# The Pool queue's spacing between loop-counted semaphore waits and the expert-row gathers

A Trainium2 kernel in raw Bass, reviewed for correctness before it was run.

## The reference

~~~python
import jax, jax.numpy as jnp
from jax import lax
import numpy as np
D_MODEL = 1024
BATCH = 1
SEQ = 512
DEPTH = 1
HEAD_DIM = D_MODEL // 16
N_FOX_HEADS = 4
N_DIL_HEADS = 4
N_CONV_GROUPS = 4
N_POOL_GROUPS = 4
D_FOX = N_FOX_HEADS * HEAD_DIM
D_DIL = N_DIL_HEADS * HEAD_DIM
D_CONV = N_CONV_GROUPS * HEAD_DIM
D_POOL = N_POOL_GROUPS * HEAD_DIM
D_MIX = D_FOX + D_DIL + D_CONV + D_POOL
POOL_GROUP = D_POOL // N_POOL_GROUPS
IN_SIZES = (D_FOX, D_FOX, D_FOX, D_DIL, D_DIL, D_DIL, D_CONV, D_CONV, D_CONV, D_POOL, N_FOX_HEADS)
D_IN = sum(IN_SIZES)
Q_BLOCK = 128
DILATION_PATTERNS = ((128, 1), (512, 4), (2048, 16))
CONV_WIDTH = 3
POOL_WINDOWS = (2, 4, 8, 16)
N_EXPERTS = 16
N_EXPERT_GROUPS = 4
EXPERTS_PER_GROUP = N_EXPERTS // N_EXPERT_GROUPS
TOP_K = 2
D_EXPERT = D_MODEL // 2
ALPHA = (2 * DEPTH) ** 0.25
BETA = (8 * DEPTH) ** -0.25
LN_EPS = 1e-5
kernel_name = 'hybrid_fox_dilated_conv_pool_grouped_moe'
def layer_norm(x, g, b):
    xf = x.astype(jnp.float32)
    mu = jnp.mean(xf, axis=-1, keepdims=True)
    var = jnp.mean(jnp.square(xf - mu), axis=-1, keepdims=True)
    y = (xf - mu) * lax.rsqrt(var + LN_EPS) * g.astype(jnp.float32) + b.astype(jnp.float32)
    return y.astype(x.dtype)
def to_heads(t, n_heads):
    b, s, _ = t.shape
    return t.reshape(b, s, n_heads, HEAD_DIM).transpose(0, 2, 1, 3)
def from_heads(t):
    b, h, s, d = t.shape
    return t.transpose(0, 2, 1, 3).reshape(b, s, h * d)
def forgetting_attention(q, k, v, log_f):
    B, H, S, D = q.shape
    nb = S // Q_BLOCK
    c = jnp.cumsum(log_f, axis=-1)
    qb = q.reshape(B, H, nb, Q_BLOCK, D).transpose(2, 0, 1, 3, 4)
    cqb = c.reshape(B, H, nb, Q_BLOCK).transpose(2, 0, 1, 3)
    kpos = jnp.arange(S)
    scale = D ** -0.5
    def block(args):
        qi, ci, bi = args
        s = jnp.einsum('bhqd,bhkd->bhqk', qi, k).astype(jnp.float32) * scale
        s = s + (ci[..., :, None] - c[..., None, :])
        qpos = bi * Q_BLOCK + jnp.arange(Q_BLOCK)
        s = jnp.where(kpos[None, :] <= qpos[:, None], s, -jnp.inf)
        p = jax.nn.softmax(s, axis=-1)
        return jnp.einsum('bhqk,bhkd->bhqd', p.astype(v.dtype), v)
    out = lax.map(block, (qb, cqb, jnp.arange(nb)))
    return out.transpose(1, 2, 0, 3, 4).reshape(B, H, S, D)
def banded_window_attention(q, k, v, window):
    B, G, L, D = q.shape
    nb = -(-L // Q_BLOCK)
    Lp = nb * Q_BLOCK
    pad_end = ((0, 0), (0, 0), (0, Lp - L), (0, 0))
    pad_front = ((0, 0), (0, 0), (Q_BLOCK, 0), (0, 0))
    q = jnp.pad(q, pad_end)
    kp = jnp.pad(jnp.pad(k, pad_end), pad_front)
    vp = jnp.pad(jnp.pad(v, pad_end), pad_front)
    def banded(t):
        prev = t[:, :, :Lp].reshape(B, G, nb, Q_BLOCK, D)
        cur = t[:, :, Q_BLOCK:].reshape(B, G, nb, Q_BLOCK, D)
        return jnp.concatenate([prev, cur], axis=3)
    kb, vb = banded(kp), banded(vp)
    qb = q.reshape(B, G, nb, Q_BLOCK, D)
    s = jnp.einsum('bgnqd,bgnkd->bgnqk', qb, kb).astype(jnp.float32) * (D ** -0.5)
    qpos = jnp.arange(nb)[:, None] * Q_BLOCK + jnp.arange(Q_BLOCK)[None, :]
    kpos = jnp.arange(nb)[:, None] * Q_BLOCK - Q_BLOCK + jnp.arange(2 * Q_BLOCK)[None, :]
    dist = qpos[:, :, None] - kpos[:, None, :]
    valid = (dist >= 0) & (dist <= window) & (kpos[:, None, :] >= 0)
    s = jnp.where(valid, s, -jnp.inf)
    lse = jax.nn.logsumexp(s, axis=-1, keepdims=True)
    p = jnp.exp(s - lse)
    o = jnp.einsum('bgnqk,bgnkd->bgnqd', p.astype(v.dtype), vb)
    return o.reshape(B, G, Lp, D)[:, :, :L], lse[..., 0].reshape(B, G, Lp)[:, :, :L]
def dilated_attention(q, k, v):
    B, H, S, D = q.shape
    outs, lses = [], []
    for w, r in DILATION_PATTERNS:
        L = S // r
        def split(t):
            return t.reshape(B, H, L, r, D).transpose(0, 1, 3, 2, 4).reshape(B, H * r, L, D)
        o, lse = banded_window_attention(split(q), split(k), split(v), w // r)
        outs.append(o.reshape(B, H, r, L, D).transpose(0, 1, 3, 2, 4).reshape(B, H, S, D))
        lses.append(lse.reshape(B, H, r, L).transpose(0, 1, 3, 2).reshape(B, H, S))
    wts = jax.nn.softmax(jnp.stack(lses), axis=0)
    return jnp.einsum('pbhs,pbhsd->bhsd', wts.astype(q.dtype), jnp.stack(outs))
def short_conv_mixer(b_gate, c_gate, h, conv_w):
    u = c_gate * h
    y = lax.conv_general_dilated(u, conv_w[:, None, :], window_strides=(1,),
                                 padding=((CONV_WIDTH - 1, 0),),
                                 dimension_numbers=('NWC', 'WIO', 'NWC'),
                                 feature_group_count=u.shape[-1])
    return b_gate * y
def multiscale_pool_mixer(u, pool_w, pool_scale):
    B, S, C = u.shape
    uf = u.astype(jnp.float32)
    cs0 = jnp.pad(jnp.cumsum(uf, axis=1), ((0, 0), (1, 0), (0, 0)))
    t = jnp.arange(S)
    groups = []
    for gi, w in enumerate(POOL_WINDOWS):
        sl = slice(gi * POOL_GROUP, (gi + 1) * POOL_GROUP)
        c = cs0[:, :, sl]
        lagged = jnp.pad(c, ((0, 0), (w - 1, 0), (0, 0)))[:, :S]
        count = jnp.minimum(t + 1, w).astype(jnp.float32)[None, :, None]
        groups.append((c[:, 1:] - lagged) / count - uf[:, :, sl])
    p = jnp.stack(groups, axis=2).astype(u.dtype)
    y = jnp.einsum('bsgc,gcd->bsgd', p, pool_w).reshape(B, S, C)
    return y * pool_scale
def route(x2, w_router, router_bias):
    T = x2.shape[0]
    s = jax.nn.sigmoid((x2 @ w_router).astype(jnp.float32))
    sel = s + router_bias.astype(jnp.float32)
    grp = sel.reshape(T, N_EXPERT_GROUPS, EXPERTS_PER_GROUP)
    grp_score = jnp.sum(lax.top_k(grp, TOP_K)[0], axis=-1)
    best = jnp.argmax(grp_score, axis=-1)
    in_group = (jnp.arange(N_EXPERTS) // EXPERTS_PER_GROUP)[None, :] == best[:, None]
    _, idx = lax.top_k(jnp.where(in_group, sel, -jnp.inf), TOP_K)
    gate = jnp.take_along_axis(s, idx, axis=-1)
    gate = gate / jnp.sum(gate, axis=-1, keepdims=True)
    return jnp.sum(jax.nn.one_hot(idx, N_EXPERTS, dtype=jnp.float32) * gate[..., None], axis=1)
def moe_ffn(x, comb, w_gate, w_up, w_down):
    B, S, D = x.shape
    x2 = x.reshape(-1, D)
    out = jnp.zeros(x2.shape, jnp.float32)
    for e in range(N_EXPERTS):
        h = jax.nn.silu(x2 @ w_gate[e]) * (x2 @ w_up[e])
        out = out + comb[:, e:e + 1] * (h @ w_down[e]).astype(jnp.float32)
    return out.astype(x.dtype).reshape(B, S, D)
def setup_inputs(seed: int = 0) -> dict:
    key = jax.random.key(seed)
    ks = jax.random.split(key, 17)
    f32 = jnp.float32
    nrm = lambda k, shape: jax.random.normal(k, shape, f32)
    return {
        'x': nrm(ks[0], (BATCH, SEQ, D_MODEL)),
        'w_in': nrm(ks[1], (DEPTH, D_MODEL, D_IN)) * D_MODEL ** -0.5,
        'b_f': 2.0 + 0.1 * nrm(ks[2], (DEPTH, N_FOX_HEADS)),
        'conv_w': nrm(ks[3], (DEPTH, CONV_WIDTH, D_CONV)) * CONV_WIDTH ** -0.5,
        'pool_w': nrm(ks[4], (DEPTH, N_POOL_GROUPS, POOL_GROUP, POOL_GROUP)) * POOL_GROUP ** -0.5,
        'pool_scale': 1.0 + 0.02 * nrm(ks[5], (DEPTH, D_POOL)),
        'w_o': nrm(ks[6], (DEPTH, D_MIX, D_MODEL)) * (D_MIX ** -0.5 * BETA),
        'ln1_g': 1.0 + 0.02 * nrm(ks[7], (DEPTH, D_MODEL)),
        'ln1_b': 0.02 * nrm(ks[8], (DEPTH, D_MODEL)),
        'w_router': nrm(ks[9], (D_MODEL, N_EXPERTS)) * D_MODEL ** -0.5,
        'router_bias': 0.01 * nrm(ks[10], (N_EXPERTS,)),
        'w_gate': nrm(ks[11], (DEPTH, N_EXPERTS, D_MODEL, D_EXPERT)) * D_MODEL ** -0.5,
        'w_up': nrm(ks[12], (DEPTH, N_EXPERTS, D_MODEL, D_EXPERT)) * D_MODEL ** -0.5,
        'w_down': nrm(ks[13], (DEPTH, N_EXPERTS, D_EXPERT, D_MODEL)) * (D_EXPERT ** -0.5 * BETA),
        'ln2_g': 1.0 + 0.02 * nrm(ks[14], (DEPTH, D_MODEL)),
        'ln2_b': 0.02 * nrm(ks[15], (DEPTH, D_MODEL)),
    }
def reference(x, w_in, b_f, conv_w, pool_w, pool_scale, w_o, ln1_g, ln1_b,
              w_router, router_bias, w_gate, w_up, w_down, ln2_g, ln2_b):
    B, S, D = x.shape
    offsets = [int(o) for o in np.cumsum(IN_SIZES)[:-1]]
    for l in range(DEPTH):
        proj = x @ w_in[l]
        fq, fk, fv, dq, dk, dv, cb, cc, ch, pu, fl = jnp.split(proj, offsets, axis=-1)
        log_f = jax.nn.log_sigmoid((fl + b_f[l]).astype(jnp.float32)).transpose(0, 2, 1)
        ya = from_heads(forgetting_attention(to_heads(fq, N_FOX_HEADS), to_heads(fk, N_FOX_HEADS),
                                             to_heads(fv, N_FOX_HEADS), log_f))
        yb = from_heads(dilated_attention(to_heads(dq, N_DIL_HEADS), to_heads(dk, N_DIL_HEADS),
                                          to_heads(dv, N_DIL_HEADS)))
        yc = short_conv_mixer(cb, cc, ch, conv_w[l])
        yd = multiscale_pool_mixer(pu, pool_w[l], pool_scale[l])
        mix = jnp.concatenate([ya, yb, yc, yd], axis=-1) @ w_o[l]
        x = layer_norm(ALPHA * x + mix, ln1_g[l], ln1_b[l])
        comb = route(x.reshape(-1, D), w_router, router_bias)
        x = layer_norm(ALPHA * x + moe_ffn(x, comb, w_gate[l], w_up[l], w_down[l]), ln2_g[l], ln2_b[l])
    return x
_drawn_inputs = setup_inputs
def setup_inputs(seed=0):
    import zlib
    import numpy as np
    out = dict(_drawn_inputs(seed))
    spreads = {}
    factors = {'b_f': 26.32, 'pool_scale': 4.196, 'ln2_g': 8.275, 'ln2_b': 8.237}
    for name, (base, spread) in spreads.items():
        noise = np.random.default_rng([zlib.crc32(name.encode()), seed]).standard_normal(out[name].shape)
        drawn = base * np.exp(spread * noise) if base else spread * noise
        out[name] = __import__('jax').numpy.asarray(drawn.astype(out[name].dtype))
    for name, factor in factors.items():
        out[name] = (out[name] * factor).astype(out[name].dtype)
    return out
~~~

## The kernel before

This version passed the check below.

Parts that the change does not touch are left out, as marked.

~~~python
from contextlib import ExitStack
import numpy as np
import concourse.bass as bass
from concourse import mybir
F32 = mybir.dt.float32
BF16 = mybir.dt.bfloat16
I32 = mybir.dt.int32
U32 = mybir.dt.uint32
ALU = mybir.AluOpType
ACT = mybir.ActivationFunctionType
AX = mybir.AxisListType
P = 128
S = 512
D = 1024
NT = S // P
NC = D // P
HD = D // 16
GW = 4 * HD
NH = 8
E = 16
EG = 4
F = D // 2
NF = F // P
CAP = 96
CHUNKS = -(-S // CAP)
EROWS = CHUNKS * CAP
PATTERNS = ((128, 1), (512, 4), (2048, 16))
WINDOWS = (2, 4, 8, 16)
ALPHA = 2.0 ** 0.25
EPS = 1e-5
NEG = -1e30
SPLIT = 640
OFF = [P * (i * (i + 1) // 2) for i in range(NT)]
PROBS = P * (NT * (NT + 1) // 2)
BLOCKS = ["fq", "fk", "fv", "dq", "dk", "dv", "pu", "cc", "ch", "cb"]
BLOCK_COL = dict(fq=0, fk=1, fv=2, dq=3, dk=4, dv=5, cb=6, cc=7, ch=8, pu=9)
NSLOT = 6
UNITS0 = [("fq", 0), ("fq", 1), ("fk", 0), ("fk", 1), ("fv", 0), ("fv", 1)]
FILL = [[("dq", 0), ("dq", 1)], [("dk", 0), ("dk", 1)], [("dv", 0), ("dv", 1)], [("pu", 0), ("pu", 1)],
        [("cc", 0), ("ch", 0)], [("cb", 0), ("cc", 1)], [("ch", 1), ("cb", 1)], []]
UNITS = UNITS0 + [u for f in FILL for u in f] + [("pool", 0), ("pool", 1)]
NX = 2 * NT
ON_DVE = ("fv", "dv", "ch", "cb")
# ... lines 44 to 51 left out
C_IDENT = 0
C_TRI = C_IDENT + P
C_DIL = C_TRI + P
C_UP = C_DIL + S
C_POOL = C_UP + S
C_LOW = C_POOL + 34
C_ROW = C_LOW + 16
C_TOK = C_ROW + E
NCONST = C_TOK + 1 + NT
# ... lines 61 to 78 left out
    c[:, C_TOK] = np.arange(P)
    c[:, C_TOK + 1:C_TOK + 1 + NT] = P * np.arange(NT)
    selectors = np.repeat(np.eye(4, dtype=np.float32), P, axis=1)
    return c, selectors, np.broadcast_to(np.arange(EROWS, dtype=np.float32), (P, EROWS)).copy()
def build(nc, x, w_in, b_f, conv_w, pool_w, pool_scale, w_o, ln1_g, ln1_b, w_router, router_bias,
          w_gate, w_up, w_down, ln2_g, ln2_b, consts, selectors, slot_numbers, out):
    x1_rows = nc.dram_tensor("x1_rows", [S, D], F32, kind="Internal").ap()
    y_rows = nc.dram_tensor("y_rows", [E * EROWS, D], F32, kind="Internal").ap()
    x_v = x.rearrange("a (t p) d -> (a t) p d", p=P)
    out_v = out.rearrange("a (t p) d -> (a t) p d", p=P)
    w_in_v = w_in.rearrange("l (c p) n -> p (l c) n", p=P)
    w_o_v = w_o.rearrange("l (c p) n -> p (l c) n", p=P)
    w_gate_v = w_gate.rearrange("l e (p c) n -> (l e) p (c n)", c=NC)
    w_up_v = w_up.rearrange("l e (p c) n -> (l e) p (c n)", c=NC)
    w_down_v = w_down.rearrange("l e (c p) n -> (l e) p c n", p=P)
    w_router_v = w_router.rearrange("(p c) n -> p c n", c=NC)
    x1_rows_v = x1_rows.rearrange("(t p) d -> t p d", p=P)
    with ExitStack() as ctx:
        def sb(name, shape, dt=F32):
            return ctx.enter_context(nc.sbuf_tensor(name, shape, dt))
        def sem(name):
            return ctx.enter_context(nc.semaphore(name))
        WREG = NC * F
        wbuf = sb("wbuf", [P, 6 * WREG])
        x_sb = sb("x_sb", [P, NT, D])
        ln_gb = sb("ln_gb", [P, 2, D])
        heads_region = sb("heads_region", [P, NH * S])
        v_region = sb("v_region", [P, 2 * NT * GW])
        probs_region = sb("probs_region", [P, 4 * PROBS])
        cbc_region = sb("cbc_region", [P, 2 * S])
        mix_region = sb("mix_region", [P, NC * S])
        local_region = sb("local_region", [P, 2082])
        osb_region = sb("osb_region", [P, 2 * NT * P])
        cst = sb("cst", [P, NCONST])
        small = sb("small", [P, 1424])
        gate_w = [wbuf[:, 3 * b * WREG:(3 * b + 1) * WREG].rearrange("p (c n) -> p c n", c=NC) for b in range(2)]
        up_w = [wbuf[:, (3 * b + 1) * WREG:(3 * b + 2) * WREG].rearrange("p (c n) -> p c n", c=NC) for b in range(2)]
        down_w = [wbuf[:, (3 * b + 2) * WREG:(3 * b + 3) * WREG].rearrange("p (c n) -> p c n", c=NF)
                  for b in range(2)]
        in_w = [wbuf[:, s * NC * GW:(s + 1) * NC * GW].rearrange("p (c n) -> p c n", c=NC) for s in range(NSLOT)]
        o_w = wbuf[:, 3 * WREG:5 * WREG].rearrange("p (c n) -> p c n", c=NC)
        xT = wbuf[:, 5 * WREG:6 * WREG].rearrange("p (c s) -> p c s", c=NC)
        qkT = heads_region[:, :].rearrange("p (m s) -> p m s", m=NH)
        v_sb = v_region[:, :].rearrange("p (g t n) -> p g t n", g=2, t=NT)
        probs = [probs_region[:, b * PROBS:(b + 1) * PROBS] for b in range(2)]
        probsT = [probs_region[:, (2 + b) * PROBS:(3 + b) * PROBS] for b in range(2)]
        cbc = [cbc_region[:, b * S:(b + 1) * S] for b in range(2)]
        mixT = mix_region[:, :].rearrange("p (c s) -> p c s", c=NC)
        osb = [osb_region[:, b * NT * P:(b + 1) * NT * P].rearrange("p (t n) -> p t n", t=NT) for b in range(2)]
        conv_c = local_region[:, 0:512]
        conv_u = local_region[:, 512:512 + 514]
        pool_u = [local_region[:, 1026 + 528 * c:1554 + 528 * c] for c in range(2)]
        pool_a, pool_b = ln_gb[:, 0, 0:528], ln_gb[:, 1, 0:528]
        cT = mix_region[0:4, 2 * S:3 * S]
        select_head = mix_region[0:4, 3 * S:4 * S]
        x1p = heads_region[:, :].rearrange("p (t c q) -> p t c q", t=NT, c=NC)
        x1T = probs_region[:, 0:NC * S].rearrange("p (c s) -> p c s", c=NC)
        xg = [v_region[:, b * D:(b + 1) * D] for b in range(2)]
        xgT = local_region[:, 0:NC * CAP].rearrange("p (c s) -> p c s", c=NC)
        act_g = local_region[:, 768:768 + NF * CAP]
        hT = local_region[:, 1152:1152 + NF * CAP]
        y_sb = [mix_region[:, b * D:(b + 1) * D] for b in range(2)]
        onehot = [osb_region[:, b * 192:(b + 1) * 192].bitcast(BF16).rearrange("p (t s) -> p t s", t=NT)
                  for b in range(2)]
        slots = cbc_region[:, 0:EROWS]
        ya = [probs_region[:, (2 * b) * D:(2 * b + 1) * D] for b in range(2)]
        yb = [probs_region[:, (2 * b + 1) * D:(2 * b + 2) * D] for b in range(2)]
        ident = cst[:, C_IDENT:C_IDENT + P]
        tri = cst[:, C_TRI:C_TRI + P]
# ... lines 148 to 150 left out
        def piece(n):
            at[0] += n
            return small[:, at[0] - n:at[0]]
        w_f = piece(NC * 4).rearrange("p (c n) -> p c n", c=NC)
        bf_b = piece(4)
# ... lines 156 to 159 left out
        rbias = piece(E)
        eps = piece(1)
        z_f = piece(16)
        az_f = piece(16)
        ls_f = piece(16)
        c_col = piece(16)
        peak = piece(4 * NH)
        npeak = piece(4 * NH)
        total = piece(4 * NH)
        rtotal = piece(4 * NH)
        stats = piece(12)
        moments = piece(2 * NT)
        lnv = piece(NT)
        r0 = piece(NT)
        nwt = piece(4)
        rstd = piece(NT)
        nmr = piece(NT)
        sg = piece(64)
        sel = piece(64)
        rank = piece(64)
        inpair = piece(64)
        chosen = piece(64)
        first = piece(64)
        tmp64 = piece(64)
        posm = piece(64)
        gscore = piece(16)
        grank = piece(16)
        gates = piece(2 * NT)
        gsum = piece(NT)
        yrow_f = piece(2 * NT)
        yrow = piece(2 * NT).bitcast(U32)
        idx = [piece(1).bitcast(U32) for _ in range(2)]
        most_f = piece(1)
        most = piece(1).bitcast(I32)
        at[0] += at[0] % 2
        chosen_b = piece(32).bitcast(BF16)
        upper_b = piece(64).bitcast(BF16)
        ones_b = piece(64).bitcast(BF16)
        tok_b = piece(4).bitcast(BF16)
        cmp_a = osb_region[:, 512:768]
        cmp_b = osb_region[:, 768:1024]
        bank = [ctx.enter_context(nc.psum_tensor(f"bank{b}", [P, 512], F32)) for b in range(8)]
        unit_bank = bank[0:2]
        score_bank = bank[2:4]
        turn_bank = bank[4:6]
        head_bank = bank[6]
        misc_bank = bank[7]
        logit_bank = bank[6]
        count_bank = bank[7]
        g_bank, u_bank, xg_bank, y_bank, idx_bank = bank[0], bank[1], bank[2:4], bank[4:6], bank[6]
        x_in = [sem(f"x_in{t}") for t in range(NT)]
        ident_in, wf_in, consts_in, select_in = sem("ident_in"), sem("wf_in"), sem("consts_in"), sem("select_in")
        bf_in, chan_in, router_in = sem("bf_in"), sem("chan_in"), sem("router_in")
        poolw_in, ln1_in, ln2_in, slots_in, wo_in = (sem("poolw_in"), sem("ln1_in"), sem("ln2_in"), sem("slots_in"),
                                                     sem("wo_in"))
        block_in = [sem(f"block_in_{b}") for b in BLOCKS]
        gate_in = [sem(f"gate_in{b}") for b in range(2)]
        up_in = [sem(f"up_in{b}") for b in range(2)]
        down_in = [sem(f"down_in{b}") for b in range(2)]
        unit_full, unit_act, unit_dve = sem("unit_full"), sem("unit_act"), sem("unit_dve")
        fl_full, az_ready, sp_ready, ls_ready = sem("fl_full"), sem("az_ready"), sem("sp_ready"), sem("ls_ready")
        cum_full, cum_act = sem("cum_full"), sem("cum_act")
        bias_ready = sem("bias_ready")
        score_full, peak_ready, exp_ready = sem("score_full"), sem("peak_ready"), sem("exp_ready")
        turn_full, turn_dve, turn_act = sem("turn_full"), sem("turn_dve"), sem("turn_act")
        head_full, head_dve = sem("head_full"), sem("head_dve")
        pair_full, pair_act = sem("pair_full"), sem("pair_act")
        pads_ready, pool_ready = sem("pads_ready"), sem("pool_ready")
        wo_full, wo_free = sem("wo_full"), sem("wo_free")
        var_ready, rsq_ready, ln_half, x1_dve, x1_pool, x1p_ready = (
            sem("var_ready"), sem("rsq_ready"), sem("ln_half"), sem("x1_dve"), sem("x1_pool"), sem("x1p_ready"))
        x1_out = sem("x1_out")
        x1t_full, x1t_act, x1t_dve = sem("x1t_full"), sem("x1t_act"), sem("x1t_dve")
        logit_full, esig_ready, chosen_ready, count_full = (sem("logit_full"), sem("esig_ready"),
                                                            sem("chosen_ready"), sem("count_full"))
        tok_ready, yrow_ready, most_ready, ax_ready = (sem("tok_ready"), sem("yrow_ready"), sem("most_ready"),
                                                       sem("ax_ready"))
        onehot_ready, idx_full, idx_ready = sem("onehot_ready"), sem("idx_full"), sem("idx_ready")
        rows_in = [sem(f"rows_in{b}") for b in range(2)]
        xg_full, xg_act, xg_dve = sem("xg_full"), sem("xg_act"), sem("xg_dve")
        g_full, eg_ready, silu_ready, u_full, h_ready = (sem("g_full"), sem("eg_ready"), sem("silu_ready"),
                                                         sem("u_full"), sem("h_ready"))
        y_full, y_act, y_dve = sem("y_full"), sem("y_act"), sem("y_dve")
        y_out = [sem(f"y_out{b}") for b in range(2)]
        m_step = {n: sem(f"more_{n}") for n in ("onehot", "idx_full", "idx", "rows", "xg_full", "xg", "g_full", "eg",
                                                "u_full", "h", "y_full", "y", "out", "gate_in", "up_in", "down_in",
                                                "dve", "onehot_pe")}
        ya_in = [sem(f"ya_in{b}") for b in range(2)]
        yb_in = [sem(f"yb_in{b}") for b in range(2)]
        fin_var, fin_rsq, fin_norm, fin_g, fin_ready = (sem("fin_var"), sem("fin_rsq"), sem("fin_norm"),
                                                        sem("fin_g"), sem("fin_ready"))
        fin_sum = sem("fin_sum")
        out_done = [sem(f"out_done{b}") for b in range(2)]
        dve_step, act_step, pool_step = sem("dve_step"), sem("act_step"), sem("pool_step")
        npeak_ready = sem("npeak_ready")
        def unit_emptied(eng, n):
            eng.wait_ge(unit_act if unit_engine(n) == "act" else unit_dve, unit_count(n))
        def wait_apart(eng, tally, signal, value):
            eng.wait_ge(signal, value)
            eng.reg_add(tally, tally, 1)
        def experts(eng, body):
            with eng.Fori(0, E // 2 - 1) as i:
                for b in range(2):
                    body(i * 2 + b, i, b, True, True)
            body(E - 2, E // 2 - 1, 0, True, False)
            body(E - 1, E // 2 - 1, 1, False, False)
        def more_chunks(eng, body, after=None):
            eng.wait_ge(most_ready, 1)
            peak_rows = eng.value_load(most[0:1, :], min_val=0, max_val=S)
            with eng.If(peak_rows > CAP):
                with eng.Fori(0, E) as e:
                    with eng.Fori(1, CHUNKS) as j:
                        body(e, j, e * (CHUNKS - 1) + (j - 1))
                if after:
                    after()
        block = ctx.enter_context(nc.Block())
        @block.sync
        def _(sp):
            for t in range(NT):
                sp.dma_start(x_sb[:, t, :], x_v[t]).then_inc(x_in[t], 16)
                if t == 0:
                    sp.dma_start(ident, consts[:, C_IDENT:C_IDENT + P]).then_inc(ident_in, 16)
            sp.dma_start(w_f, w_in_v[:, :, 10 * GW:10 * GW + 4]).then_inc(wf_in, 16)
            def load_block(n):
                col = BLOCK_COL[BLOCKS[n]] * GW
                sp.dma_start(in_w[n % NSLOT], w_in_v[:, :, col:col + GW]).then_inc(block_in[n], 16)
            def block_multiplied(n):
                sp.wait_ge(unit_full, unit_no((BLOCKS[n], 1)) + 1)
            load_block(0)
            load_block(1)
            sp.dma_start(bf_b, b_f.broadcast_to([P, 4])).then_inc(bf_in, 16)
            sp.dma_start(select_head, selectors).then_inc(select_in, 16)
            sp.dma_start(cst[:, P:], consts[:, P:]).then_inc(consts_in, 16)
            for n in range(2, NSLOT):
# ... lines 294 to 365 left out
        def _(pe):
# ... lines 367 to 589 left out
            pe.wait_ge(rows_in[0], 16)
            turn_rows(xg[0]).then_inc(xg_full, 1)
            def expert(e, i, b, ahead1, ahead2):
                pe.wait_ge(xg_act, e + 1)
# ... lines 594 to 602 left out
                if ahead1:
                    pe.wait_ge(rows_in[1 - b], i * 16 + 16 * (b + 1))
                    turn_rows(xg[1 - b]).then_inc(xg_full, 1)
                pe.wait_ge(down_in[b], i * 16 + 16)
                pe.wait_ge(h_ready, e + 1)
# ... lines 608 to 611 left out
            def more(e, j, n):
                pe.wait_ge(m_step["onehot"], n + 1)
                token_numbers(idx_bank[0:CAP, 0:1], onehot[0]).then_inc(m_step["idx_full"], 1)
                pe.wait_ge(m_step["rows"], 16 * (n + 1))
                turn_rows(xg[0]).then_inc(m_step["xg_full"], 1)
                pe.wait_ge(m_step["xg"], n + 1)
                pe.wait_ge(m_step["gate_in"], 16 * (n + 1))
# ... lines 619 to 629 left out
        def _(dve):
# ... lines 631 to 644 left out
            done(nc.vector.tensor_tensor(z_f.rearrange("p (t h) -> p t h", h=4),
                                         misc_bank[:, 0:16].rearrange("p (t h) -> p t h", h=4),
                                         bf_b.unsqueeze(1).broadcast_to([P, NT, 4]), ALU.add))
            nc.vector.scalar_tensor_tensor(out=az_f, in0=z_f, scalar=-1.0, in1=z_f, op0=ALU.mult,
                                           op1=ALU.max).then_inc(az_ready, 1)
# ... lines 650 to 663 left out
            def row_peaks(h):
# ... lines 665 to 668 left out
                for i in range(NT):
# ... lines 670 to 673 left out
                    nc.vector.tensor_tensor_reduce(out=p, in0=score_bank[s % 2][:, 0:n],
                                                   in1=(p if h < 4 else dil[:, S - n:S]), scale=1.0, scalar=-3.0e38,
                                                   op0=ALU.add, op1=ALU.max,
                                                   accum_out=peak[:, s:s + 1]).then_inc(peak_ready, 1)
                    dve.wait_ge(peak_ready, s + 1)
# ... lines 679 to 697 left out
            def convolve(u):
# ... lines 699 to 701 left out
                if name == "ch":
# ... lines 703 to 710 left out
                    for k in (1, 0):
                        done(nc.vector.scalar_tensor_tensor(out=conv_c, in0=conv_u[:, k:k + S],
                                                            scalar=conv_k[:, c, k:k + 1], in1=conv_c,
                                                            op0=ALU.mult, op1=ALU.add))
                else:
                    nc.vector.tensor_tensor(mixT[:, 4 + c, :], unit_bank[n % 2][:, :], conv_c, ALU.mult)\
# ... lines 717 to 728 left out
            def rsqrt_refined(t):
                m, v = moments[:, 2 * t:2 * t + 1], moments[:, 2 * t + 1:2 * t + 2]
                r = r0[:, t:t + 1]
                done(nc.vector.tensor_scalar(nwt[:, 0:1], v, EPS, None, ALU.add))
                done(nc.vector.scalar_tensor_tensor(out=nwt[:, 1:2], in0=r, scalar=r, in1=nwt[:, 0:1],
                                                    op0=ALU.mult, op1=ALU.mult))
                done(nc.vector.tensor_scalar(nwt[:, 2:3], nwt[:, 1:2], -0.5, 1.5, ALU.mult, ALU.add))
                done(nc.vector.tensor_tensor(rstd[:, t:t + 1], nwt[:, 2:3], r, ALU.mult))
            def shift(t, signal):
                nc.vector.scalar_tensor_tensor(out=nmr[:, t:t + 1], in0=moments[:, 2 * t:2 * t + 1], scalar=-1.0,
                                               in1=rstd[:, t:t + 1], op0=ALU.mult, op1=ALU.mult).then_inc(signal, 1)
            def moments_of(src, t, signal):
                for half in range(2):
                    done(nc.vector.bn_stats(stats[:, 6 * half:6 * half + 6], src[:, half * 512:(half + 1) * 512]))
                nc.vector.bn_aggr(moments[:, 2 * t:2 * t + 2], stats).then_inc(signal, 1)
            def first_norm(t):
                dve.wait_ge(wo_full, t + 1)
                for half in range(2):
                    cols = slice(half * 512, (half + 1) * 512)
                    ins = nc.vector.scalar_tensor_tensor(out=x_sb[:, t, cols], in0=x_sb[:, t, cols], scalar=ALPHA,
                                                         in1=bank[2 * (t % 2) + half][:, :], op0=ALU.mult,
                                                         op1=ALU.add)
                ins.then_inc(wo_free, 1)
                dve.wait_ge(wo_free, t + 1)
# ... lines 753 to 757 left out
                nc.vector.tensor_scalar(x_sb[:, t, :], x_sb[:, t, :], rstd[:, t:t + 1], nmr[:, t:t + 1], ALU.mult,
                                        ALU.add).then_inc(ln_half, 1)
                dve.wait_ge(ln_half, 2 * t + 2)
                if t == 0:
                    dve.wait_ge(ln1_in, 32)
                done(nc.vector.tensor_tensor(x_sb[:, t, 0:SPLIT], x_sb[:, t, 0:SPLIT], ln_gb[:, 0, 0:SPLIT], ALU.mult))
                nc.vector.tensor_tensor(x_sb[:, t, 0:SPLIT], x_sb[:, t, 0:SPLIT], ln_gb[:, 1, 0:SPLIT],
                                        ALU.add).then_inc(x1_dve, 1)
            def empty_x1(t):
                dve.wait_ge(x1t_full, t + 1)
# ... lines 768 to 774 left out
            def ranked(dst, src, groups):
# ... lines 776 to 786 left out
                done(nc.vector.tensor_tensor(a3, a3, low, ALU.mult))
                done(nc.vector.tensor_tensor(a, a, b, ALU.add))
                done(nc.vector.tensor_reduce(dst, a.rearrange("p (g j) -> p g j", j=4), AX.X, ALU.add))
            def by_group(ap):
                return ap.rearrange("p (g e) -> p g e", e=4)
            dve.wait_ge(esig_ready, 1)
            done(nc.vector.tensor_scalar(tmp64, sg, 1.0, None, ALU.add))
            done(nc.vector.reciprocal(sg, tmp64))
            done(nc.vector.tensor_tensor(sel.rearrange("p (t e) -> p t e", e=E), sg.rearrange("p (t e) -> p t e", e=E),
                                         rbias.unsqueeze(1).broadcast_to([P, NT, E]), ALU.add))
            ranked(rank, sel, 16)
            done(nc.vector.tensor_scalar(inpair, rank, 1.5, None, ALU.is_lt))
            done(nc.vector.tensor_tensor(tmp64, inpair, sel, ALU.mult))
            done(nc.vector.tensor_reduce(gscore, by_group(tmp64), AX.X, ALU.add))
            ranked(grank, gscore, NT)
            done(nc.vector.tensor_scalar(grank, grank, 0.5, None, ALU.is_lt))
# ... lines 803 to 806 left out
            done(nc.vector.tensor_tensor(posm, count_bank[:, 0:64], chosen, ALU.mult))
            done(nc.vector.tensor_scalar(posm, posm, -1.0, None, ALU.add))
            def mark_slots(e, hot, first_slot=0):
                return nc.vector.tensor_tensor(
# ... lines 811 to 813 left out
            def number_rows(e, b):
                dve.wait_ge(idx_full, e + 1)
                nc.vector.tensor_copy(idx[b][0:CAP, :], idx_bank[0:CAP, 0:1]).then_inc(idx_ready, 1)
            dve.wait_ge(slots_in, 16)
            for b in range(2):
# ... lines 819 to 822 left out
            nc.vector.tensor_copy(most[0:1, :], most_f[0:1, :]).then_inc(most_ready, 1)
            dve.wait_ge(xg_full, 1)
            nc.vector.tensor_copy(xgT[:, 4:8, :], xg_bank[1][:, 0:4 * CAP].rearrange("p (c s) -> p c s", c=4))\
                .then_inc(xg_dve, 1)
# ... lines 827 to 829 left out
            done(nc.vector.tensor_tensor(tmp64, sg, chosen, ALU.mult))
            done(nc.vector.tensor_reduce(gsum, by_tile(tmp64), AX.X, ALU.add))
            done(nc.vector.reciprocal(gsum, gsum))
            done(nc.vector.tensor_tensor(by_tile(inpair), by_tile(posm),
                                         cst[:, C_ROW:C_ROW + E].unsqueeze(1).broadcast_to([P, NT, E]), ALU.add))
            for k in range(2):
                if k == 1:
                    done(nc.vector.tensor_tensor(first, chosen, first, ALU.subtract))
                done(nc.vector.tensor_tensor(tmp64, sg, first, ALU.mult))
                done(nc.vector.tensor_reduce(gates[:, NT * k:NT * k + NT], by_tile(tmp64), AX.X, ALU.add))
                done(nc.vector.tensor_tensor(gates[:, NT * k:NT * k + NT], gates[:, NT * k:NT * k + NT], gsum,
                                             ALU.mult))
                done(nc.vector.tensor_tensor(tmp64, inpair, first, ALU.mult))
                done(nc.vector.tensor_reduce(yrow_f[:, NT * k:NT * k + NT], by_tile(tmp64), AX.X, ALU.add))
            nc.vector.tensor_copy(yrow, yrow_f).then_inc(yrow_ready, 1)
            for t in range(NT):
# ... lines 846 to 848 left out
            PER = 2
            def silu_up(step, n):
                nc.vector.tensor_scalar(act_g, act_g, 1.0, None, ALU.add).then_inc(step, 1)
                dve.wait_ge(step, n + 1)
                nc.vector.reciprocal(act_g, act_g).then_inc(step, 1)
                dve.wait_ge(step, n + 2)
                return nc.vector.tensor_tensor(act_g, g_bank[:, 0:NF * CAP], act_g, ALU.mult)
            def expert(e, i, b, ahead1, ahead2):
# ... lines 857 to 867 left out
                if ahead1:
                    dve.wait_ge(xg_full, e + 2)
                    nc.vector.tensor_copy(xgT[:, 4:8, :], xg_bank[1][:, 0:4 * CAP]
                                          .rearrange("p (c s) -> p c s", c=4)).then_inc(xg_dve, 1)
# ... lines 872 to 876 left out
            def more(e, j, n):
                mark_slots(e, onehot[0], j * CAP).then_inc(m_step["onehot"], 1)
                dve.wait_ge(m_step["idx_full"], n + 1)
                nc.vector.tensor_copy(idx[0][0:CAP, :], idx_bank[0:CAP, 0:1]).then_inc(m_step["idx"], 1)
                dve.wait_ge(m_step["xg_full"], n + 1)
                for k in range(2):
                    ins = nc.vector.tensor_copy(xgT[:, 4 * k:4 * k + 4, :], xg_bank[k][:, 0:4 * CAP]
# ... lines 884 to 898 left out
            for t in range(NT):
                b = t % 2
                dve.wait_ge(ya_in[b], 16 * (t // 2 + 1))
                done(nc.vector.scalar_tensor_tensor(out=ya[b], in0=ya[b], scalar=gates[:, t:t + 1], in1=x_sb[:, t, :],
                                                    op0=ALU.mult, op1=ALU.add))
                dve.wait_ge(yb_in[b], 16 * (t // 2 + 1))
                done(nc.vector.scalar_tensor_tensor(out=ya[b], in0=yb[b], scalar=gates[:, NT + t:NT + t + 1],
                                                    in1=ya[b], op0=ALU.mult, op1=ALU.add))
                moments_of(ya[b], t, fin_var)
                dve.wait_ge(fin_rsq, t + 1)
# ... lines 909 to 912 left out
                if t:
                    dve.wait_ge(fin_g, t)
                    nc.vector.tensor_tensor(ya[1 - b], ya[1 - b], ln_gb[:, 1, :], ALU.add).then_inc(fin_ready, 1)
            dve.wait_ge(fin_g, NT)
            b = (NT - 1) % 2
            nc.vector.tensor_tensor(ya[b], ya[b], ln_gb[:, 1, :], ALU.add).then_inc(fin_ready, 1)
        @block.scalar
        def _(act):
# ... lines 921 to 1001 left out
            nc.scalar.copy(mixT[:, 3, :], misc_bank[:, :]).then_inc(pair_act, 1)
            def rsqrt(t, ready, signal):
                act.wait_ge(ready, t + 1)
                done(nc.scalar.activation(lnv[:, t:t + 1], moments[:, 2 * t + 1:2 * t + 2], ACT.Ln, bias=eps))
                nc.scalar.activation(r0[:, t:t + 1], lnv[:, t:t + 1], ACT.Exp, scale=-0.5).then_inc(signal, 1)
            def empty_x1(t):
                act.wait_ge(x1t_full, t + 1)
# ... lines 1009 to 1014 left out
                nc.scalar.copy(x1p[:, t], x_sb[:, t, :].rearrange("p (q c) -> p c q", c=NC)).then_inc(x1p_ready, 1)
                if t:
                    empty_x1(t - 1)
            empty_x1(NT - 1)
            act.wait_ge(logit_full, NT)
            nc.scalar.activation(sg, logit_bank[:, 0:64], ACT.Exp, scale=-1.0).then_inc(esig_ready, 1)
            act.wait_ge(xg_full, 1)
            nc.scalar.copy(xgT[:, 0:4, :], xg_bank[0][:, 0:4 * CAP].rearrange("p (c s) -> p c s", c=4))\
                .then_inc(xg_act, 1)
            def expert(e, i, b, ahead1, ahead2):
                act.wait_ge(g_full, e + 1)
                act.wait_ge(h_ready, e)
                nc.scalar.activation(act_g, g_bank[:, 0:NF * CAP], ACT.Exp, scale=-1.0).then_inc(eg_ready, 1)
                if ahead1:
                    act.wait_ge(xg_full, e + 2)
                    nc.scalar.copy(xgT[:, 0:4, :], xg_bank[0][:, 0:4 * CAP]
                                   .rearrange("p (c s) -> p c s", c=4)).then_inc(xg_act, 1)
                act.wait_ge(y_full, e + 1)
                act.wait_ge(y_out[b], i * 16)
                nc.scalar.copy(y_sb[b][0:CAP, 0:512], y_bank[0][0:CAP, :]).then_inc(y_act, 1)
            experts(act, expert)
            def more(e, j, n):
                act.wait_ge(m_step["g_full"], n + 1)
                nc.scalar.activation(act_g, g_bank[:, 0:NF * CAP], ACT.Exp, scale=-1.0).then_inc(m_step["eg"], 1)
            act.wait_ge(h_ready, E)
            more_chunks(act, more)
            for t in range(NT):
                rsqrt(t, fin_var, fin_rsq)
                act.wait_ge(fin_sum, t + 1)
                nc.scalar.activation(ya[t % 2], ya[t % 2], ACT.Identity, scale=rstd[:, t:t + 1],
                                     bias=nmr[:, t:t + 1]).then_inc(fin_norm, 1)
        @block.gpsimd
        def _(pool):
            steps = [0]
            tally = pool.alloc_register("tally")
            pool.reg_mov(tally, 0)
            def done(ins):
                steps[0] += 1
                ins.then_inc(pool_step, 1)
                pool.wait_ge(pool_step, steps[0])
            done(nc.gpsimd.memset(pool_wd, 0.0))
            done(nc.gpsimd.memset(conv_u[:, 0:2], 0.0))
            for c in range(2):
                done(nc.gpsimd.memset(pool_u[c][:, 0:16], 0.0))
            done(nc.gpsimd.memset(pool_a[:, 0:16], 0.0))
            nc.gpsimd.memset(pool_b[:, 0:16], 0.0).then_inc(pads_ready, 1)
            pool.wait_ge(consts_in, 16)
            for h in range(4):
                pool.wait_ge(cum_act, 3 + h)
                if h >= 2:
                    pool.wait_ge(turn_full, NT * (h - 1))
                for i in range(NT):
                    p = probs[h % 2][:, OFF[i]:OFF[i] + (i + 1) * P]
                    done(nc.gpsimd.tensor_scalar(p, cbc[h % 2][:, 0:(i + 1) * P], c_col[:, 4 * i + h:4 * i + h + 1],
                                                 None, ALU.add))
                    ins = nc.gpsimd.tensor_tensor(p[:, i * P:(i + 1) * P], p[:, i * P:(i + 1) * P], tri, ALU.add)
                    if i < NT - 1:
                        done(ins)
                ins.then_inc(bias_ready, 1)
            def doubled(dst, src, w, rows=slice(0, P)):
                done(nc.gpsimd.tensor_tensor(dst[rows, 16:528], src[rows, 16:528], src[rows, 16 - w:528 - w], ALU.add))
            rc = cst[:, C_POOL:C_POOL + 32].rearrange("p (c k) -> p c k", c=2)
            low, high = slice(0, 64), slice(64, P)
            for c in range(2):
                pool.wait_ge(unit_act, unit_count(unit_no(("pu", c))))
                doubled(pool_a, pool_u[c], 1)
                if c == 0:
                    doubled(pool_b, pool_a, 2, high)
                else:
                    doubled(pool_b, pool_a, 2)
                    doubled(pool_a, pool_b, 4)
                    doubled(pool_b, pool_a, 8, high)
                for rows, sums in ((low, pool_a), (high, pool_b)):
                    done(nc.gpsimd.tensor_tensor(sums[rows, 16:32], sums[rows, 16:32], rc[rows, c, :], ALU.mult))
                    done(nc.gpsimd.tensor_scalar(sums[rows, 32:528], sums[rows, 32:528],
                                                 cst[rows, C_POOL + 32 + c:C_POOL + 33 + c], None, ALU.mult))
                    ins = nc.gpsimd.tensor_tensor(pool_u[c][rows, 16:528], sums[rows, 16:528],
                                                  pool_u[c][rows, 16:528], ALU.subtract)
                    if rows is low:
                        done(ins)
                ins.then_inc(pool_ready, 1)
                pool.wait_ge(pool_ready, c + 1)
            pool.wait_ge(ln1_in, 32)
            for t in range(NT):
                pool.wait_ge(ln_half, 2 * t + 2)
                v = x_sb[:, t, SPLIT:D]
                done(nc.gpsimd.tensor_tensor(v, v, ln_gb[:, 0, SPLIT:D], ALU.mult))
                nc.gpsimd.tensor_tensor(v, v, ln_gb[:, 1, SPLIT:D], ALU.add).then_inc(x1_pool, 1)
            def gather(dst, rows, numbers, signal):
                nc.gpsimd.indirect_dma_start(dst, None, rows, bass.IndirectOffsetOnAxis(ap=numbers, axis=0))\
                    .then_inc(signal, 16)
            pool.wait_ge(x1_out, 16 * NT)
            for b in range(2):
                pool.wait_ge(idx_ready, b + 1)
                gather(xg[b][0:CAP, :], x1_rows, idx[b][0:CAP, :], rows_in[b])
            def expert(e, i, b, ahead1, ahead2):
                if ahead2:
                    pool.wait_ge(idx_ready, e + 3)
                    wait_apart(pool, tally, xg_full, e + 1)
                    gather(xg[b][0:CAP, :], x1_rows, idx[b][0:CAP, :], rows_in[b])
            experts(pool, expert)
            def more(e, j, n):
                wait_apart(pool, tally, m_step["idx"], n + 1)
                gather(xg[0][0:CAP, :], x1_rows, idx[0][0:CAP, :], m_step["rows"])
                pool.wait_ge(m_step["out"], 16 * (n + 1))
            pool.wait_ge(y_out[0], 16 * (E // 2))
            pool.wait_ge(y_out[1], 16 * (E // 2))
            more_chunks(pool, more)
            pool.wait_ge(yrow_ready, 1)
            def gather_results(t):
                b = t % 2
                if t >= 2:
                    pool.wait_ge(out_done[b], 16 * (t // 2))
                    pool.wait_ge(fin_var, t - 1)
                gather(ya[b], y_rows, yrow[:, t:t + 1], ya_in[b])
                gather(yb[b], y_rows, yrow[:, NT + t:NT + t + 1], yb_in[b])
            gather_results(0)
            gather_results(1)
            pool.wait_ge(ln2_in, 32)
            for t in range(NT):
                pool.wait_ge(fin_norm, t + 1)
                nc.gpsimd.tensor_tensor(ya[t % 2], ya[t % 2], ln_gb[:, 0, :], ALU.mult).then_inc(fin_g, 1)
                if 1 <= t <= NT - 2:
                    gather_results(t + 1)
_INS = ["x", "w_in", "b_f", "conv_w", "pool_w", "pool_scale", "w_o", "ln1_g", "ln1_b", "w_router", "router_bias",
        "w_gate", "w_up", "w_down", "ln2_g", "ln2_b"]
def kernel(**inputs):
    import numpy as _np
    import concourse.bacc as _bacc
    from concourse import mybir as _mybir
    from concourse.bass_utils import run_bass_kernel_spmd as _run
    nc = _bacc.Bacc("TRN2", target_bir_lowering=False, num_devices=1)
    arrays, args = {}, []
    given = [(n, _np.ascontiguousarray(inputs[n])) for n in _INS]
    given += list(zip(["consts", "selectors", "slot_numbers"], constants()))
    for name, a in given:
        arrays[f"in_{name}_dram"] = a
        args.append(nc.dram_tensor(f"in_{name}_dram", a.shape, _mybir.dt.from_np(a.dtype), kind="ExternalInput").ap())
    out = nc.dram_tensor("out_0_dram", (1, S, D), F32, kind="ExternalOutput").ap()
# ... lines 1154 to 1157 left out
~~~

## The change

The Pool engine gathers token rows for each expert inside hardware loops, after waits whose targets depend on the loop counter. The earlier version kept those waits off the gather by placing a register addition between them. This version uses a one-element Pool addition on a small scratch tile named `idle`, so the waits precede an ordinary engine instruction and the gather follows it. The tally register goes away, `small` grows to hold the scratch, and the scratch is zeroed at the start of the Pool program.

~~~diff
--- before.py
+++ after.py
@@ -109,9 +109,9 @@
         mix_region = sb("mix_region", [P, NC * S])
         local_region = sb("local_region", [P, 2082])
         osb_region = sb("osb_region", [P, 2 * NT * P])
         cst = sb("cst", [P, NCONST])
-        small = sb("small", [P, 1424])
+        small = sb("small", [P, 1428])
         gate_w = [wbuf[:, 3 * b * WREG:(3 * b + 1) * WREG].rearrange("p (c n) -> p c n", c=NC) for b in range(2)]
         up_w = [wbuf[:, (3 * b + 1) * WREG:(3 * b + 2) * WREG].rearrange("p (c n) -> p c n", c=NC) for b in range(2)]
         down_w = [wbuf[:, (3 * b + 2) * WREG:(3 * b + 3) * WREG].rearrange("p (c n) -> p c n", c=NF)
                   for b in range(2)]
@@ -190,8 +190,9 @@
         yrow = piece(2 * NT).bitcast(U32)
         idx = [piece(1).bitcast(U32) for _ in range(2)]
         most_f = piece(1)
         most = piece(1).bitcast(I32)
+        idle = piece(2)
         at[0] += at[0] % 2
         chosen_b = piece(32).bitcast(BF16)
         upper_b = piece(64).bitcast(BF16)
         ones_b = piece(64).bitcast(BF16)
@@ -253,11 +254,8 @@
         dve_step, act_step, pool_step = sem("dve_step"), sem("act_step"), sem("pool_step")
         npeak_ready = sem("npeak_ready")
         def unit_emptied(eng, n):
             eng.wait_ge(unit_act if unit_engine(n) == "act" else unit_dve, unit_count(n))
-        def wait_apart(eng, tally, signal, value):
-            eng.wait_ge(signal, value)
-            eng.reg_add(tally, tally, 1)
         def experts(eng, body):
             with eng.Fori(0, E // 2 - 1) as i:
                 for b in range(2):
                     body(i * 2 + b, i, b, True, True)
@@ -1045,15 +1043,14 @@
                                      bias=nmr[:, t:t + 1]).then_inc(fin_norm, 1)
         @block.gpsimd
         def _(pool):
             steps = [0]
-            tally = pool.alloc_register("tally")
-            pool.reg_mov(tally, 0)
             def done(ins):
                 steps[0] += 1
                 ins.then_inc(pool_step, 1)
                 pool.wait_ge(pool_step, steps[0])
             done(nc.gpsimd.memset(pool_wd, 0.0))
+            done(nc.gpsimd.memset(idle, 0.0))
             done(nc.gpsimd.memset(conv_u[:, 0:2], 0.0))
             for c in range(2):
                 done(nc.gpsimd.memset(pool_u[c][:, 0:16], 0.0))
             done(nc.gpsimd.memset(pool_a[:, 0:16], 0.0))
@@ -1099,8 +1096,11 @@
                 pool.wait_ge(ln_half, 2 * t + 2)
                 v = x_sb[:, t, SPLIT:D]
                 done(nc.gpsimd.tensor_tensor(v, v, ln_gb[:, 0, SPLIT:D], ALU.mult))
                 nc.gpsimd.tensor_tensor(v, v, ln_gb[:, 1, SPLIT:D], ALU.add).then_inc(x1_pool, 1)
+            def wait_apart(signal, value):
+                pool.wait_ge(signal, value)
+                nc.gpsimd.tensor_tensor(idle[0:1, 1:2], idle[0:1, 0:1], idle[0:1, 0:1], ALU.add)
             def gather(dst, rows, numbers, signal):
                 nc.gpsimd.indirect_dma_start(dst, None, rows, bass.IndirectOffsetOnAxis(ap=numbers, axis=0))\
                     .then_inc(signal, 16)
             pool.wait_ge(x1_out, 16 * NT)
@@ -1109,13 +1109,13 @@
                 gather(xg[b][0:CAP, :], x1_rows, idx[b][0:CAP, :], rows_in[b])
             def expert(e, i, b, ahead1, ahead2):
                 if ahead2:
                     pool.wait_ge(idx_ready, e + 3)
-                    wait_apart(pool, tally, xg_full, e + 1)
+                    wait_apart(xg_full, e + 1)
                     gather(xg[b][0:CAP, :], x1_rows, idx[b][0:CAP, :], rows_in[b])
             experts(pool, expert)
             def more(e, j, n):
-                wait_apart(pool, tally, m_step["idx"], n + 1)
+                wait_apart(m_step["idx"], n + 1)
                 gather(xg[0][0:CAP, :], x1_rows, idx[0][0:CAP, :], m_step["rows"])
                 pool.wait_ge(m_step["out"], 16 * (n + 1))
             pool.wait_ge(y_out[0], 16 * (E // 2))
             pool.wait_ge(y_out[1], 16 * (E // 2))
~~~

## The check

The check is the build for the chip, then a run in the instruction-level simulator with its race detector on. The run must end, and the outputs must be finite and agree with the reference within bounds. The ways it can end:

A. it passes
B. a data race: two accesses to the same memory (SBUF, PSUM or DRAM) that nothing orders, a PSUM bank conflict among them
C. a semaphore race: a wait that different increments can meet, or an increment or clear that is not ordered with a wait and can change what the wait sees
D. deadlock or hang: instructions wait on each other for ever, whether the build finds the cycle, the simulator stops, or the run times out
E. NaN or inf turns up in an output or on the way
F. wrong values: finite, but they differ from the reference by more than the check allows
G. a read of memory that was never written or still holds another tile's data, or an access out of bounds
H. the build refuses the kernel: no space, an operand or instruction that the hardware rules do not allow, or a check of the builder such as low-precision accumulation
I. the chip stops the program with an error

## The review, before the run

**The scratch element (most doubtful).** `wait_apart` now issues `nc.gpsimd.tensor_tensor(idle[0:1, 1:2], idle[0:1, 0:1], idle[0:1, 0:1], ALU.add)` with no `then_inc`.
- It reads column 0 and writes column 1, so no trip reads what another trip wrote. The only writer of column 0 is `done(nc.gpsimd.memset(idle, 0.0))`, whose `pool.wait_ge(pool_step, …)` orders it first. There is no read-after-write hazard and no uninitialised read.
- Column 1 is written again on every trip. In `experts`, the call runs under `ahead2`: `Fori(0, 7)` times two bodies gives 14 writes. The two tail bodies pass `ahead2=False`. `more` can add up to 16 × (CHUNKS − 1) = 16 × 5 = 80.
- No semaphore orders trip e−1's write before trip e's. The wait `xg_full >= e + 1` follows the gather of trip e−2, not that of trip e−1. Only the Pool queue's order separates the two writes.
- Both writes are to partition 0, so one Q7 core performs them. The Trainium skill's GPSIMD Engine Reference warns of reading partitions that another core wrote. That is not this case, and nothing reads column 1.
- On the machine this is harmless. The open question is whether the detector counts same-engine write-after-write as ordered. The visible code waits almost everywhere, so it does not settle that.

**Do the waits still guard the gather?** `pool.wait_ge(idx_ready, e + 3)` and the `xg_full` wait now precede an engine instruction instead of a register op. The gather into `xg[b]` must not start before PE has finished `turn_rows(xg[b])`, which signals `xg_full`. The gather is a Pool-queue DMA behind the addition in strict FIFO, so it cannot pass the addition's wait. DVE and ACT already place loop-counted waits before compute, for example `act.wait_ge(g_full, e + 1)` then `act.wait_ge(h_ready, e)`.

**Counts.**
- For expert e the gather fetches expert e+2, and `idx_ready` e+3 is its number. `xg_full` e+1 means expert e's rows were read out of the same `xg[b]`.
- In `more`, `m_step["idx"]` n+1 precedes the gather, and `m_step["out"]` at 16(n+1) closes the trip. All targets are unchanged.
- No wait loses an increment, so no new cycle appears.

**`pool_step` numbering.** The new memset comes after `done(nc.gpsimd.memset(pool_wd, 0.0))`, so count 1 still means `pool_wd` is cleared. Later counts shift by one, but Pool's own waits use the running `steps[0]`. The pads have their own `pads_ready`. A wait in an omitted line on a higher `pool_step` value would be exposed; none is visible.

**Space in `small`.** `idle = piece(2)` sits before `at[0] += at[0] % 2` and adds an even amount, so the parity correction and the BF16 bitcast alignment are unchanged. The old layout fitted 1424, so the new one needs at most 1426 of 1428.

**SBUF total.** The bytes per partition are:
- `wbuf` 98304, `x_sb` 16384, `ln_gb` 8192, `heads_region` 16384
- `v_region` 8192, `probs_region` 20480, `cbc_region` 4096, `mix_region` 16384
- `local_region` 8328, `osb_region` 4096, `cst` 5404, `small` 5712

The sum is 211956, or about 212000 with 32-byte rounding. The Trainium skill's SBUF page gives about 208 KiB usable, which is 212992. It fits with under 1 KiB to spare.

**Operands.** The addition is fp32, SBUF only, starts at partition 0, is 4-byte aligned and has matching [1,1] shapes. It is legal on GpSimd, and its output stays 0, so no NaN arises.

**Numerics.** No value used by the result changes. `tally` has no remaining user: both call sites use the new two-argument helper, which is defined before `expert` and `more`.

**Least trust:** the repeated unsignalled write of `idle[0:1, 1:2]`. Queue order covers it, and that seems somewhat more likely to be accepted than reported.

A 0.57, B 0.31, C 0.02, D 0.02, E 0.005, F 0.015, G 0.01, H 0.045, I 0.005

Forecast: A.

## The result

The version failed with a data race.

~~~text
RaceCondition: Single-core race (core 0)
WRITE(small) without proper synchronization with prior op WRITE(small) which is Pool instruction #73, but this WRITE is only synchronized with Pool instructions through #70.
Prior Instruction I-2939 :  PL TensorTensor wait:S[xg_full]>=R[Pool_tmp_2936] out=[dt.float32@small_set+1254:[[1428, 1], [1, 1]]] in=[dt.float32@small_set+1253:[[1428, 1], [1, 1]], dt.float32@small_set+1253:[[1428, 1], [1, 1]]] op=AluOpType.add 
Current Instruction I-2949 :  PL TensorTensor wait:S[xg_full]>=R[Pool_tmp_2946] out=[dt.float32@small_set+1254:[[1428, 1], [1, 1]]] in=[dt.float32@small_set+1253:[[1428, 1], [1, 1]], dt.float32@small_set+1253:[[1428, 1], [1, 1]]] op=AluOpType.add 
~~~

## The repair

A later version passed the same check. Against the failing version:

~~~diff
--- before.py
+++ after.py
@@ -185,19 +185,18 @@
         gscore = piece(16)
         grank = piece(16)
         gates = piece(2 * NT)
         gsum = piece(NT)
         yrow_f = piece(2 * NT)
         yrow = piece(2 * NT).bitcast(U32)
         idx = [piece(1).bitcast(U32) for _ in range(2)]
         most_f = piece(1)
         most = piece(1).bitcast(I32)
-        idle = piece(2)
         at[0] += at[0] % 2
         chosen_b = piece(32).bitcast(BF16)
         upper_b = piece(64).bitcast(BF16)
         ones_b = piece(64).bitcast(BF16)
         tok_b = piece(4).bitcast(BF16)
         cmp_a = osb_region[:, 512:768]
         cmp_b = osb_region[:, 768:1024]
         bank = [ctx.enter_context(nc.psum_tensor(f"bank{b}", [P, 512], F32)) for b in range(8)]
         unit_bank = bank[0:2]
@@ -247,18 +246,19 @@
                                                 "dve", "onehot_pe")}
         ya_in = [sem(f"ya_in{b}") for b in range(2)]
         yb_in = [sem(f"yb_in{b}") for b in range(2)]
         fin_var, fin_rsq, fin_norm, fin_g, fin_ready = (sem("fin_var"), sem("fin_rsq"), sem("fin_norm"),
                                                         sem("fin_g"), sem("fin_ready"))
         fin_sum = sem("fin_sum")
         out_done = [sem(f"out_done{b}") for b in range(2)]
         dve_step, act_step, pool_step = sem("dve_step"), sem("act_step"), sem("pool_step")
         npeak_ready = sem("npeak_ready")
+        gathers_begun = sem("gathers_begun")
         def unit_emptied(eng, n):
             eng.wait_ge(unit_act if unit_engine(n) == "act" else unit_dve, unit_count(n))
         def experts(eng, body):
             with eng.Fori(0, E // 2 - 1) as i:
                 for b in range(2):
                     body(i * 2 + b, i, b, True, True)
             body(E - 2, E // 2 - 1, 0, True, False)
             body(E - 1, E // 2 - 1, 1, False, False)
         def more_chunks(eng, body, after=None):
@@ -1043,19 +1043,18 @@
                                      bias=nmr[:, t:t + 1]).then_inc(fin_norm, 1)
         @block.gpsimd
         def _(pool):
             steps = [0]
             def done(ins):
                 steps[0] += 1
                 ins.then_inc(pool_step, 1)
                 pool.wait_ge(pool_step, steps[0])
             done(nc.gpsimd.memset(pool_wd, 0.0))
-            done(nc.gpsimd.memset(idle, 0.0))
             done(nc.gpsimd.memset(conv_u[:, 0:2], 0.0))
             for c in range(2):
                 done(nc.gpsimd.memset(pool_u[c][:, 0:16], 0.0))
             done(nc.gpsimd.memset(pool_a[:, 0:16], 0.0))
             nc.gpsimd.memset(pool_b[:, 0:16], 0.0).then_inc(pads_ready, 1)
             pool.wait_ge(consts_in, 16)
             for h in range(4):
                 pool.wait_ge(cum_act, 3 + h)
                 if h >= 2:
@@ -1093,19 +1092,19 @@
                 pool.wait_ge(pool_ready, c + 1)
             pool.wait_ge(ln1_in, 32)
             for t in range(NT):
                 pool.wait_ge(ln_half, 2 * t + 2)
                 v = x_sb[:, t, SPLIT:D]
                 done(nc.gpsimd.tensor_tensor(v, v, ln_gb[:, 0, SPLIT:D], ALU.mult))
                 nc.gpsimd.tensor_tensor(v, v, ln_gb[:, 1, SPLIT:D], ALU.add).then_inc(x1_pool, 1)
             def wait_apart(signal, value):
                 pool.wait_ge(signal, value)
-                nc.gpsimd.tensor_tensor(idle[0:1, 1:2], idle[0:1, 0:1], idle[0:1, 0:1], ALU.add)
+                pool.sem_inc(gathers_begun, 1)
             def gather(dst, rows, numbers, signal):
                 nc.gpsimd.indirect_dma_start(dst, None, rows, bass.IndirectOffsetOnAxis(ap=numbers, axis=0))\
                     .then_inc(signal, 16)
             pool.wait_ge(x1_out, 16 * NT)
             for b in range(2):
                 pool.wait_ge(idx_ready, b + 1)
                 gather(xg[b][0:CAP, :], x1_rows, idx[b][0:CAP, :], rows_in[b])
             def expert(e, i, b, ahead1, ahead2):
                 if ahead2:
~~~

## Which parts matter

Each of these was run through the same check:

- only the part of the repair at lines 256 to 256 (from `def unit_emptied(eng, n):`) of the failing version: failed with a data race, as before
- only the part of the repair at lines 1052 to 1052 (from `done(nc.gpsimd.memset(idle, 0.0))`) of the failing version: read memory that it had not written, or went out of bounds ("RuntimeError: Attempt to read data for sbuf tensor small (id: 17) accessed memory that's uninitialized")
- the repair without its part at lines 194 to 194 (from `idle = piece(2)`) of the failing version: passed the check

## Why

**The fault.** `wait_apart` now ends in `nc.gpsimd.tensor_tensor(idle[0:1, 1:2], idle[0:1, 0:1], idle[0:1, 0:1], ALU.add)`. Every call writes the same word, column 1 of `idle`. The instruction carries no `then_inc`, so no semaphore of its own reports that it has finished, and no signalled Pool compute instruction stands between one addition in the loop and the next.

**Order of events.** `experts` emits two bodies inside `eng.Fori(0, E // 2 - 1)`. Both pass `ahead2` as True, so both call `wait_apart(xg_full, e + 1)`. That makes 14 writes over seven trips.

The message shows two distinct additions, I-2939 and I-2949. Each waits on `xg_full` against a register, and both write `small_set+1254`. The operand at `+1253` is `idle` column 0, so `+1254` is column 1. The pair is therefore write against write, as the message says.

The waits in front of the second addition are on `idx_ready`, which DVE raises after copying row numbers, and on `xg_full`, which PE raises after turning gathered rows. PE turns rows after waiting on the gathers' `rows_in`, not on the addition, and no printed line on DVE waits on it either. So neither wait carries news of the prior write, which agrees with the message.

**The numbers.** The message says the current write is synchronised through Pool instruction #70, while the prior write is #73. In code order the last signalled Pool instruction before the gathers is the final `.then_inc(x1_pool, 1)`. Two gathers follow, then the first addition, three places later. A gap of three fits #70 and #73 if a gather counts as one instruction. The tool's numbering rule is not shown, and a plain count of the printed memsets and tensor operations from the start of the Pool program puts that signalled instruction at 65, so the tool counts something more; this is a fit rather than a proof.

Queue position alone gave no credit. The check wanted a semaphore between two Pool writes of one word.

**What the repair does.** It replaces the addition with `pool.sem_inc(gathers_begun, 1)`. That touches no tensor, so the pair of writes no longer exists. The waits and the gathers are unchanged.

This is a real removal of the unordered write. The scratch result was never used, so nothing had to be preserved. No printed line waits on `gathers_begun`.

**What the runs of parts decide.**
- Declaring `gathers_begun` alone fails with a data race as before, so the declaration by itself is not the cure.
- Deleting only `done(nc.gpsimd.memset(idle, 0.0))` gives an uninitialised read of `small`. The memset was needed by the addition and was not the cause.
- The repair that keeps `idle = piece(2)` passes, so the scratch space is irrelevant.

What remains is the replacement of the addition, together with the semaphore it names. That pair with the memset left in place was not run. It should pass, because the memset writes once and is waited on through `done`.

Giving the addition a signal and a wait counted per call should also order the writes (not run).

**Not settled.** The calls in `more` repeat the same write. The tool stopped at its first report, so nothing shows whether that path would be reported too. Nothing shown explains why the loop-counted wait must be kept apart from the gather.

## On a chip

Very likely only the checker objects to this pair of writes. By the code, every addition writes 0 to a word that nothing reads, so no order of the two writes can change a result. The Trainium skill's GPSIMD Engine Reference adds that one Q7 core serves partition 0 and starts its next instruction after finishing its share of the last; no chip run is shown.

## The review in hindsight

The review named the cause and chose another letter. It wrote "No semaphore orders trip e−1's write before trip e's." and, two sentences later, "Only the Pool queue's order separates the two writes." That is the reported race.

The step that went wrong is the closing judgement: "Queue order covers it, and that seems somewhat more likely to be accepted than reported." It named the detector's treatment of same-engine writes as an open question and gave a data race 0.31, but leaned towards queue position being accepted, after conceding that "the visible code waits almost everywhere".

That habit was evidence in itself. In the Pool program, `done` adds a signal and a wait to nearly every instruction whose bytes are touched again, and `pool.wait_ge(pool_ready, c + 1)` does the same where `done` is not used. The new addition was a repeated write of one word with neither.

The harmlessness on the machine was argued correctly, but the check asks about ordering, not about values. The reasoning on gather counts, `small` and the initial memset holds up: no run contradicted it, and the run that deleted the memset confirmed that the addition needs it.

## What to carry to other kernels

When an engine instruction is added only for its place in the queue, list the bytes it writes and ask which semaphore separates each write from the next, within a trip and between trips. In this check, queue order on Pool did not count as synchronisation for two writes of one word, even though the value was dead. If the filler needs no data, check whether one that touches no tensor, such as the semaphore increment here, would serve; a stand-alone increment of that kind, with no wait for the earlier engine work and no drain before it, does not show that this work has completed. Keep the question of whether the order matters on the chip apart from the question of whether the race detector can see the order.
